# A change to a kernel

A Trainium2 kernel in Tile. Each change is traced through the code before it is run; then its result is given, and at the end why.

## The inputs

From the reference program:

~~~python
D_MODEL = 1024
BATCH = 1
SEQ = 2048
DEPTH = 2
N_MIXERS = 4
CONV_WIDTH = 3
CONV_DIM = D_MODEL
DIL_WINDOWS = (128, 512, 2048)
DIL_RATES = (1, 4, 16)
DIL_HEADS = 8
DIL_HEAD_DIM = D_MODEL // DIL_HEADS
DIL_DIM = DIL_HEADS * DIL_HEAD_DIM
SWA_HALF = 128
SWA_Q_HEADS = 16
SWA_KV_HEADS = 4
SWA_HEAD_DIM = 64
SWA_DIM = SWA_Q_HEADS * SWA_HEAD_DIM
DIFF_HEADS = 8
DIFF_HEAD_DIM = D_MODEL // (2 * DIFF_HEADS)
DIFF_DIM = DIFF_HEADS * 2 * DIFF_HEAD_DIM
Q_BLOCK = 128
ROPE_THETA = 10000.0
NORM_EPS = 1e-6
SUBLN_EPS = 1e-5
NEG_INF = -1e30
kernel_name = "hybrid_interleaved_bidir_encoder"
_drawn_inputs = setup_inputs
def setup_inputs(seed: int = 0) -> dict:
    key = jax.random.key(seed)
    ks = iter(jax.random.split(key, 32))
    nrm = lambda shape, s: jax.random.normal(next(ks), shape, jnp.float32) * s
    D = D_MODEL
    nA, nB, nC, nD = (_layers_of_type(t) for t in range(N_MIXERS))
    G = len(DIL_RATES)
    swa_in = 2 * SWA_DIM + 2 * SWA_KV_HEADS * SWA_HEAD_DIM
    return dict(
        x=nrm((BATCH, SEQ, D), 1.0),
        c=nrm((BATCH, D), 1.0),
        norm_g=1.0 + nrm((DEPTH, D), 0.02),
        w_mod=nrm((DEPTH, D, 3 * D), 0.5 * D ** -0.5),
        b_mod=nrm((DEPTH, 3 * D), 0.02),
        conv_w_in=nrm((nA, D, 4 * CONV_DIM), D ** -0.5),
        conv_k=nrm((nA, CONV_WIDTH, CONV_DIM), CONV_WIDTH ** -0.5),
        conv_w_out=nrm((nA, CONV_DIM, D), CONV_DIM ** -0.5),
        dil_w_in=nrm((nB, D, (2 * G + 2) * DIL_DIM), D ** -0.5),
        dil_w_out=nrm((nB, DIL_DIM, D), DIL_DIM ** -0.5),
        swa_w_in=nrm((nC, D, swa_in), D ** -0.5),
        swa_sink=nrm((nC, SWA_Q_HEADS), 1.0),
        swa_w_out=nrm((nC, SWA_DIM, D), SWA_DIM ** -0.5),
        diff_w_in=nrm((nD, D, 4 * DIFF_DIM), D ** -0.5),
        diff_lambda=nrm((nD, 4, DIFF_HEAD_DIM), 0.1),
        diff_subln_g=1.0 + nrm((nD, 2 * DIFF_HEAD_DIM), 0.02),
        diff_w_out=nrm((nD, DIFF_DIM, D), DIFF_DIM ** -0.5),
        final_g=1.0 + nrm((D,), 0.02),
    )
def setup_inputs(seed=0):
    import zlib
    import numpy as np
    out = dict(_drawn_inputs(seed))
    spreads = {}
    factors = {'norm_g': 5.216, 'final_g': 2.87}
    for name, (base, spread) in spreads.items():
        noise = np.random.default_rng([zlib.crc32(name.encode()), seed]).standard_normal(out[name].shape)
        drawn = base * np.exp(spread * noise) if base else spread * noise
        out[name] = __import__('jax').numpy.asarray(drawn.astype(out[name].dtype))
    for name, factor in factors.items():
        out[name] = (out[name] * factor).astype(out[name].dtype)
    return out
~~~

## The kernel

This version passes the check below. Parts that the changes do not touch are left out, as marked.

~~~python
import concourse.bass as bass
import concourse.tile as tile
from concourse import mybir
from concourse.masks import make_identity
F32 = mybir.dt.float32
F32R = mybir.dt.float32r
AF = mybir.ActivationFunctionType
ALU = mybir.AluOpType
AX = mybir.AxisListType
PSUM = bass.MemoryType.PSUM
DRAM = bass.MemoryType.DRAM
P = 128
S = 2048
D = 1024
KT = D // P
CH = 512
NCH = S // CH
NH = 8
NG = 3
RATES = (1, 4, 16)
EPS = 1e-6
SCALE = 128.0 ** -0.5
C_C, C_G, C_FG, C_B, C_K, C_END = 0, 8, 24, 32, 80, 104
def build(tc, nc, a):
    V, SC, G, PE, SY = nc.vector, nc.scalar, nc.gpsimd, nc.tensor, nc.sync
    const = tc.alloc_tile_pool(name="const", bufs=1)
    dram = tc.alloc_tile_pool(name="dram", bufs=1, space=DRAM)
    x1_d = [dram.tile([P, KT, CH], F32, name=f"x1_d{c}") for c in range(NCH)]
    q_d = [[dram.tile([P, S], F32, name=f"q_d{h}_{g}") for g in range(NG)] for h in range(NH)]
    k_d = [[dram.tile([P, S], F32, name=f"k_d{h}_{g}") for g in range(NG)] for h in range(NH)]
    z_d = [dram.tile([P, S], F32, name=f"z_d{h}") for h in range(NH)]
    v_d = [dram.tile([S, P], F32, name=f"v_d{h}") for h in range(NH)]
    y_d = [dram.tile([P, S], F32, name=f"y_d{h}") for h in range(NH)]
    st_d = [dram.tile([2, NG, S], F32, name=f"st_d{h}") for h in range(NH)]
    al_d = [dram.tile([NG, S], F32, name=f"al_d{h}") for h in range(NH)]
    sm = const.tile([P, C_END], F32, name="sm")
    SY.dma_start(out=sm, in_=a["small"])
    ident = const.tile([P, P], F32, name="ident")
    make_identity(nc, ident)
    ones = const.tile([P, P], F32, name="ones")
    V.memset(ones, 1.0)
    sc = const.tile([P, KT], F32, name="sc")
    SC.activation(out=sc, in_=sm[:, C_C:C_C + KT], func=AF.Silu)
    mod = const.tile([P, 48], F32, name="mod")
    amul = const.tile([P, 2 * KT], F32, name="amul")
    tl = const.tile([P, KT], F32, name="tl")
    ps_mm = tc.alloc_tile_pool(name="ps_mm", bufs=7, space=PSUM)
    ps_s = tc.alloc_tile_pool(name="ps_s", bufs=1, space=PSUM)
    def mod_cols(pool, layer, j0, bufs, kb):
        n = 4 * P
        acc = pool.tile([P, n], F32, name="macc", bufs=1)
        for k0 in range(0, KT, kb):
            w = pool.tile([P, kb, n], F32, name="mw", bufs=bufs)
            SY.dma_start(out=w, in_=a["w_mod"][layer, k0 * P:(k0 + kb) * P, j0 * P:j0 * P + n]
                         .rearrange("(k p) n -> p k n", p=P))
            for i in range(kb):
                kt = k0 + i
                if kt == 0:
                    V.tensor_scalar(out=acc, in0=w[:, i, :], scalar1=sc[:, 0:1], scalar2=None, op0=ALU.mult)
                else:
                    V.scalar_tensor_tensor(out=acc, in0=w[:, i, :], scalar=sc[:, kt:kt + 1], in1=acc,
                                           op0=ALU.mult, op1=ALU.add)
        col = layer * 24 + j0
        ps = ps_mm.tile([P, CH], F32, name="mm")
        for j in range(4):
            PE.transpose(out=ps[:, j * P:(j + 1) * P], in_=acc[:, j * P:(j + 1) * P], identity=ident)
        V.tensor_reduce(out=mod[:, col:col + 4], in_=ps.rearrange("p (j k) -> p j k", k=P),
                        op=ALU.add, axis=AX.X)
        V.tensor_tensor(out=mod[:, col:col + 4], in0=mod[:, col:col + 4],
                        in1=sm[:, C_B + col:C_B + col + 4], op=ALU.add)
        if 8 <= j0 < 16:
            o = layer * KT + j0 - 8
            V.scalar_tensor_tensor(out=amul[:, o:o + 4], in0=mod[:, col:col + 4], scalar=1.0,
                                   in1=sm[:, C_G + o:C_G + o + 4], op0=ALU.add, op1=ALU.mult)
    def load_w(w, raws, src, j0=0, ncol=None):
        ncol = ncol or src.shape[-1]
        n = 1024 // src.shape[-1]
        for k0 in range(0, KT, n):
            raw = raws.tile([P, n, src.shape[-1]], F32, name="wraw", bufs=2)
            sl = slice(k0, k0 + n)
            cl = slice(j0, j0 + src.shape[-1])
            SY.dma_start(out=raw, in_=src[:, sl, :])
            SC.copy(out=w[:, 0, sl, cl], in_=raw)
            G.tensor_tensor(out=w[:, 1, sl, cl], in0=raw, in1=w[:, 0, sl, cl].bitcast(F32), op=ALU.subtract)
    def load_pair(wpool, s0, s1=None):
        w = wpool.tile([P, 2, KT, 2 * P], F32R, name="w", bufs=2)
        load_w(w, wpool, s0)
        if s1 is not None:
            load_w(w, wpool, s1, P)
        return w
    def gemm(ps, lhs, rhs, kts=range(KT), start=True, stop=True):
        n = len(kts)
        for i, kt in enumerate(kts):
            for j, (l, r) in enumerate(((0, 0), (0, 1), (1, 0))):
                PE.matmul(ps, lhs(l, kt), rhs(r, kt), start=start and i == 0 and j == 0,
                          stop=stop and i == n - 1 and j == 2)
    def w_of(w, j=0):
        return lambda l, kt: w[:, l, kt, j * P:(j + 1) * P]
    def h_of(slot, lo=0, n=None):
        hi = lo + (n or slot.shape[-1])
        return lambda r, kt: slot[:, r, kt, lo:hi]
    def split(hi, lo, src):
        SC.copy(out=hi, in_=src)
        V.tensor_tensor(out=lo, in0=src, in1=hi.bitcast(F32), op=ALU.subtract)
    def rstd_pe(pool, xs, n):
        ps = ps_s.tile([P, CH], F32, name="ss")
        for kt, x in enumerate(xs):
            sq = pool.tile([P, CH], F32, name="sq", bufs=2)[:, 0:n]
            SC.activation(out=sq, in_=x, func=AF.Square)
            PE.matmul(ps[:, 0:n], ones, sq, start=kt == 0, stop=kt == KT - 1)
        return rstd_ps(pool, ps, n)
    def rstd_of(pool, acc, n):
        ps = ps_s.tile([P, CH], F32, name="ss")
        PE.matmul(ps[:, 0:n], ones, acc[:, 0:n], start=True, stop=True)
        return rstd_ps(pool, ps, n)
    def rstd_ps(pool, ps, n):
        var = pool.tile([P, CH], F32, name="var", bufs=1)[:, 0:n]
        r = pool.tile([P, CH], F32, name="rstd", bufs=1)[:, 0:n]
        V.tensor_scalar(out=var, in0=ps[:, 0:n], scalar1=1.0 / D, scalar2=EPS, op0=ALU.mult, op1=ALU.add)
        SC.activation(out=r, in_=var, func=AF.Sqrt)
        V.reciprocal(out=r, in_=r)
        V.scalar_tensor_tensor(out=var, in0=var, scalar=-0.5, in1=r, op0=ALU.mult, op1=ALU.mult)
        V.tensor_tensor(out=var, in0=var, in1=r, op=ALU.mult)
        V.scalar_tensor_tensor(out=r, in0=var, scalar=1.5, in1=r, op0=ALU.add, op1=ALU.mult)
        return r
    class SumSq:
        def __init__(self, pool, n):
            self.pool, self.n = pool, n
            self.acc = pool.tile([P, CH], F32, name="acc", bufs=2)[:, 0:n]
            self.first = True
        def add(self, x):
            if self.first:
                SC.activation(out=self.acc, in_=x, func=AF.Square)
                self.first = False
                return
            sq = self.pool.tile([P, CH], F32, name="sq", bufs=1)[:, 0:self.n]
            SC.activation(out=sq, in_=x, func=AF.Square)
            V.tensor_tensor(out=self.acc, in0=self.acc, in1=sq, op=ALU.add)
    def modulate(slot, xs, r, layer):
        for kt in range(KT):
            x = xs[kt]
            o = layer * KT + kt
            am = amul[:, o:o + 1]
            sh = mod[:, layer * 24 + kt:layer * 24 + kt + 1]
            hi, lo = slot[:, 0, kt, :], slot[:, 1, kt, :]
            if kt % 2 == 0:
                V.scalar_tensor_tensor(out=x, in0=x, scalar=am, in1=r, op0=ALU.mult, op1=ALU.mult)
                SC.activation(out=hi, in_=x, func=AF.Identity, bias=sh)
                V.scalar_tensor_tensor(out=lo, in0=x, scalar=sh, in1=hi.bitcast(F32), op0=ALU.add, op1=ALU.subtract)
            else:
                G.tensor_tensor(out=x, in0=x, in1=r, op=ALU.mult)
                V.tensor_scalar(out=x, in0=x, scalar1=am, scalar2=sh, op0=ALU.mult, op1=ALU.add)
                SC.copy(out=hi, in_=x)
                G.tensor_tensor(out=lo, in0=x, in1=hi.bitcast(F32), op=ALU.subtract)
    def load_xs(pool, src, o, n, w=None):
        xs = []
        for kt in range(KT):
            x = pool.tile([P, w or CH], F32, name="xk" if w is None else "xh", bufs=10 if w is None else KT)[:, 0:n]
            SY.dma_start(out=x, in_=src[:, kt, o:o + n])
            xs.append(x)
        return xs
    def norm(pool, slot, xs, layer):
        n = slot.shape[-1]
        s = SumSq(pool, n)
        for x in xs:
            s.add(x)
        modulate(slot, xs, rstd_of(pool, s.acc, n), layer)
    wp = tc.alloc_tile_pool(name="wp", bufs=2, side="right")
    hp = tc.alloc_tile_pool(name="hA", bufs=1, side="right")
    st = tc.alloc_tile_pool(name="st", bufs=1)
    NA = 342
    hA = []
    xs0 = load_xs(st, a["x"], 0, NA)
    r0 = rstd_pe(st, xs0, NA)
    wA = [load_pair(wp, a["w0"][0], a["w0"][1])]
    for j0 in (0, 8, 4, 12):
        mod_cols(st, 0, j0, 3, 2)
    for i in range(3):
        s = hp.tile([P, 2, KT, NA], F32R, name=f"hA{i}")
        if i == 0:
            modulate(s, xs0, r0, 0)
        else:
            xs0 = load_xs(st, a["x"], i * NA, NA)
            modulate(s, xs0, rstd_pe(st, xs0, NA), 0)
        hA.append(s)
    st.release()
    yp = tc.alloc_tile_pool(name="yp", bufs=2)
    bgs = iter([(0, 16), (0, 20), (1, 0), (1, 4), (1, 8), (1, 12), (1, 16), (1, 20)])
    def in_proj(half, hs, ys):
        lp = tc.alloc_tile_pool(name=f"l0{half}", bufs=2)
        T0 = 0 if half == 0 else S // 2
        n_in = [s.shape[-1] for s in hs]
        tot = sum(n_in)
        for e in range(KT):
            t = lp.tile([P, 1028], F32, name="t")
            if half == 0:
                V.memset(t[:, 0:1], 0.0)
                w = wA.pop() if wA else load_pair(wp, a["w0"][4 * e], a["w0"][4 * e + 1])
            else:
                V.tensor_copy(out=t[:, 0:1], in_=tl[:, e:e + 1])
                V.memset(t[:, tot + 1:tot + 2], 0.0)
                w = load_pair(wp, a["w0"][4 * e], a["w0"][4 * e + 1])
            o = 0
            for s, n in zip(hs, n_in):
                pc = ps_mm.tile([P, CH], F32, name="mm")[:, 0:n]
                gemm(pc, w_of(w, 0), h_of(s))
                px = ps_mm.tile([P, CH], F32, name="mm")[:, 0:n]
                gemm(px, w_of(w, 1), h_of(s))
                cg = lp.tile([P, CH], F32, name="cg")[:, 0:n]
                SC.copy(out=cg, in_=pc)
                V.tensor_tensor(out=t[:, 1 + o:1 + o + n], in0=px, in1=cg, op=ALU.mult)
                o += n
            if half == 0:
                V.tensor_copy(out=tl[:, e:e + 1], in_=t[:, S // 2:S // 2 + 1])
            w = load_pair(wp, a["w0"][4 * e + 2], a["w0"][4 * e + 3])
            o = 0
            for s, n in zip(hs, n_in):
                n = min(n, S // 2 - o)
                pz = ps_mm.tile([P, CH], F32, name="mm")[:, 0:n]
                gemm(pz, w_of(w, 0), h_of(s, 0, n))
                pb = ps_mm.tile([P, CH], F32, name="mm")[:, 0:n]
                gemm(pb, w_of(w, 1), h_of(s, 0, n))
                u = lp.tile([P, CH], F32, name="u")[:, 0:n]
                SC.activation(out=u, in_=pz, func=AF.Silu)
                V.tensor_tensor(out=u, in0=pb, in1=u, op=ALU.mult)
                cv = lp.tile([P, CH], F32, name="cv")[:, 0:n]
                kc = [sm[:, C_K + q * KT + e:C_K + q * KT + e + 1] for q in range(3)]
                SC.activation(out=cv, in_=t[:, o:o + n], func=AF.Copy, scale=kc[0])
                V.scalar_tensor_tensor(out=cv, in0=t[:, o + 1:o + 1 + n], scalar=kc[1], in1=cv,
                                       op0=ALU.mult, op1=ALU.add)
                V.scalar_tensor_tensor(out=cv, in0=t[:, o + 2:o + 2 + n], scalar=kc[2], in1=cv,
                                       op0=ALU.mult, op1=ALU.add)
                V.tensor_tensor(out=cv, in0=cv, in1=u, op=ALU.mult)
                for c in range(2):
                    lo, hi = max(o, c * CH), min(o + n, (c + 1) * CH)
                    if lo < hi:
                        sl = slice(lo - c * CH, hi - c * CH)
                        split(ys[c][:, 0, e, sl], ys[c][:, 1, e, sl], cv[:, lo - o:hi - o])
                o += n
            if e % 2:
                mod_cols(lp, *next(bgs), 2, 1)
        lp.release()
    def y_tile():
        return yp.tile([P, 2, KT, CH], F32R, name="y")
    ys = [y_tile(), y_tile()]
    in_proj(0, hA, ys)
    hp.release()
    hp = tc.alloc_tile_pool(name="hB", bufs=2, side="right")
    op = tc.alloc_tile_pool(name="oA", bufs=1)
    hB = []
    for pd in range(KT // 2):
        w = load_pair(wp, a["wo0"][2 * pd], a["wo0"][2 * pd + 1])
        for c in range(2):
            for j in range(2):
                d = 2 * pd + j
                x = op.tile([P, CH], F32, name="xo", bufs=2)
                SY.dma_start(out=x, in_=a["x"][:, d, c * CH:(c + 1) * CH])
                ps = ps_mm.tile([P, CH], F32, name="mm")
                gemm(ps, w_of(w, j), h_of(ys[c]))
                V.scalar_tensor_tensor(out=x, in0=ps, scalar=mod[:, 16 + d:17 + d], in1=x,
                                       op0=ALU.mult, op1=ALU.add)
                SY.dma_start(out=x1_d[c][:, d, :], in_=x)
        if pd < 2:
            s = hp.tile([P, 2, KT, CH], F32R, name="hB")
            norm(op, s, load_xs(op, a["x"], (pd + 2) * CH, CH), 0)
            hB.append(s)
    op.release()
    ys = [y_tile(), y_tile()]
    in_proj(1, hB, ys)
    hp.release()
    hp = tc.alloc_tile_pool(name="hC", bufs=2, side="right")
    op = tc.alloc_tile_pool(name="oB", bufs=1)
    h1 = {}
    for c in (2, 3):
        xs = load_xs(op, a["x"], c * CH, CH)
        ss = SumSq(op, CH)
        for pd in range(KT // 2):
            w = load_pair(wp, a["wo0"][2 * pd], a["wo0"][2 * pd + 1])
            for j in range(2):
                d = 2 * pd + j
                ps = ps_mm.tile([P, CH], F32, name="mm")
                gemm(ps, w_of(w, j), h_of(ys[c - 2]))
                V.scalar_tensor_tensor(out=xs[d], in0=ps, scalar=mod[:, 16 + d:17 + d], in1=xs[d],
                                       op0=ALU.mult, op1=ALU.add)
                SY.dma_start(out=x1_d[c][:, d, :], in_=xs[d])
                ss.add(xs[d])
            if c == 2 and pd in (0, 2):
                cc = pd // 2
                h1[cc] = hp.tile([P, 2, KT, CH], F32R, name="hC")
                for lo in (0, CH // 2):
                    norm(op, h1[cc][:, :, :, lo:lo + CH // 2], load_xs(op, x1_d[cc], lo, CH // 2, CH // 2), 1)
        r = rstd_of(op, ss.acc, CH)
        h1[c] = y_tile()
        modulate(h1[c], xs, r, 1)
    def z_part(w, pr, cs):
        for c in cs:
            for j in range(2):
                ps = ps_mm.tile([P, CH], F32, name="mm")
                gemm(ps, w_of(w, j), h_of(h1[c]))
                zs = op.tile([P, CH], F32, name="xk", bufs=10)
                SC.activation(out=zs, in_=ps, func=AF.Silu)
                SY.dma_start(out=z_d[2 * pr + j][:, c * CH:(c + 1) * CH], in_=zs)
    wz = [load_pair(wp, a["wz"][0], a["wz"][1]), load_pair(wp, a["wz"][2], a["wz"][3])]
    z_part(wz[0], 0, (0, 1, 2))
    z_part(wz[1], 1, (0, 1, 2))
    z_part(wz[0], 0, (3,))
    z_part(wz[1], 1, (3,))
    for pr in (2, 3):
        z_part(load_pair(wp, a["wz"][2 * pr], a["wz"][2 * pr + 1]), pr, range(NCH))
    op.release()
    l1 = tc.alloc_tile_pool(name="l1", bufs=1)
    cos = l1.tile([P, S], F32, name="cos")
    sin = l1.tile([P, S], F32, name="sin")
    SY.dma_start(out=cos, in_=a["cos"])
    SY.dma_start(out=sin, in_=a["sin"])
    l1v = tc.alloc_tile_pool(name="l1v", bufs=1)
    for p in range(NCH):
        w = load_pair(wp, a["wv"][p])
        for c in range(NCH):
            vt = l1v.tile([P, 4, 2 * P], F32, name="vt", bufs=2)
            for tb in range(0, 4, 2):
                ps = ps_mm.tile([P, CH], F32, name="mm")
# ... lines 323 to 330 left out
    l1r = tc.alloc_tile_pool(name="l1r", bufs=2)
    for hd in range(NH):
        for g in range(NG):
# ... lines 334 to 337 left out
            Rs = [l1r.tile([P, S], F32, name=f"R{j}", bufs=1) for j in range(2)]
            for c in (3, 2, 0, 1):
                cs = slice(c * CH, (c + 1) * CH)
                for j in range(2):
                    ps = ps_mm.tile([P, CH], F32, name="mm")
                    gemm(ps, w_of(w, j), h_of(h1[c]))
                    sw = l1r.tile([P, CH], F32, name="sw", bufs=1)
                    SC.copy(out=sw[0:64], in_=ps[64:128])
                    SC.copy(out=sw[64:128], in_=ps[0:64])
                    m1 = l1r.tile([P, CH], F32, name="m1", bufs=1)
                    V.tensor_tensor(out=m1, in0=ps, in1=cos[:, cs], op=ALU.mult)
                    G.tensor_tensor(out=sw, in0=sw, in1=sin[:, cs], op=ALU.mult)
                    V.tensor_tensor(out=Rs[j].rearrange("p (r j) -> p j r", r=r)[:, c * n:(c + 1) * n, :],
                                    in0=m1.rearrange("p (j r) -> p j r", r=r),
                                    in1=sw.rearrange("p (j r) -> p j r", r=r), op=ALU.add)
            SY.dma_start(out=q_d[hd][g], in_=Rs[0])
            SY.dma_start(out=k_d[hd][g], in_=Rs[1])
    l1r.release()
    l1.release()
    yp.release()
    hp.release()
    wp.release()
    ps_s.release()
    ps_mm.release()
    LAG = 38
    UN = 24
    sl2 = tc.alloc_tile_pool(name="sl2", bufs=1)
    qkp = tc.alloc_tile_pool(name="qkp", bufs=2)
    at = tc.alloc_tile_pool(name="at", bufs=2, side="right")
    ps_t = tc.alloc_tile_pool(name="ps_t", bufs=3, space=PSUM)
    ps_o = tc.alloc_tile_pool(name="ps_o", bufs=2, space=PSUM)
    ps_q = tc.alloc_tile_pool(name="ps_q", bufs=3, space=PSUM, side="right")
    mask = at.tile([P, 7 * P], F32, name="mask", bufs=1)
    SY.dma_start(out=mask, in_=a["mask"])
    NB = (16, 4, 1)
    stats, qk, prs, als, vts, zts, Os, po_now, aqs, pts = {}, {}, {}, {}, {}, {}, {}, {}, {}, {}
    def block(g, b):
        res, i = divmod(b, NB[g])
        base = res * (S // RATES[g])
        if g == 2:
            return base, [(base, b)], 6 * P
        last = S // RATES[g] - P
        vi = i if g == 0 else 4 * i + res
        step = 1 if g == 0 else 4
        chunks = [(base + max(0, i * P - 64), vi), (base + min(last, i * P + 64), vi + step)]
        return base + i * P, chunks, (2 if i == 0 else 4 if i == NB[g] - 1 else 0) * P
    def load_qk(hd, g, u):
        if u == 0:
            qk[hd, g] = [qkp.tile([P, S], F32, name=n) for n in ("q", "k")]
            SY.dma_start(out=qk[hd, g][0], in_=q_d[hd][g])
            SY.dma_start(out=qk[hd, g][1], in_=k_d[hd][g])
    def pass1(hd, g, u):
        if u == 0 and g == 0:
            stats[hd] = at.tile([P, NG, 2, 16], F32, name="stat")
        q, k = qk[hd, g]
        stat = stats[hd]
        pq = ps_q.tile([P, 2, 2 * P], F32, name="pq")
        pr = at.tile([P, 2, 2 * P], F32, name="pr", bufs=LAG + 2)
        prs[hd, g, u] = pr
        for j in range(2):
            b = 2 * u + j
            q0, chunks, mcol = block(g, b)
            n = len(chunks) * P
            if n == P or chunks[1][0] - chunks[0][0] == P:
                PE.matmul(pq[:, j, 0:n], q[:, q0:q0 + P], k[:, chunks[0][0]:chunks[0][0] + n], start=True, stop=True)
            else:
                for ci, (kk, _) in enumerate(chunks):
                    PE.matmul(pq[:, j, ci * P:(ci + 1) * P], q[:, q0:q0 + P], k[:, kk:kk + P], start=True, stop=True)
            V.tensor_tensor_reduce(out=pr[:, j, 0:n], in0=pq[:, j, 0:n], in1=mask[:, mcol:mcol + n],
                                   scale=-SCALE, scalar=3.0e38, op0=ALU.add, op1=ALU.min,
                                   accum_out=stat[:, g, 0, b:b + 1])
            SC.activation(out=pr[:, j, 0:n], in_=pr[:, j, 0:n], func=AF.Exp, scale=-1.0,
                          bias=stat[:, g, 0, b:b + 1], accum_out=stat[:, g, 1, b:b + 1])
    def exchange_a(hd):
        stat = stats.pop(hd)
        pst = ps_t.tile([P, 2, 2, P], F32, name="pt").rearrange("p a b q -> p (a b q)")
        PE.transpose(out=pst[0:96, 0:P], in_=stat.rearrange("p g s b -> p (g s b)"), identity=ident)
        sT = at.tile([96, P], F32, name="sT", bufs=1)
        SC.copy(out=sT[0:32].rearrange("p (r a) -> p r a", r=16),
                in_=pst[0:32, 0:P].rearrange("p (a r) -> p r a", r=16))
        SC.copy(out=sT[32:64].rearrange("p (b a) -> p b a", b=4),
                in_=pst[32:64, 0:P].rearrange("p (a b) -> p b a", b=4))
        SC.copy(out=sT[64:96], in_=pst[64:96, 0:P])
        for s_ in range(2):
            SY.dma_start(out=st_d[hd][s_, 0].rearrange("(r i a) -> i r a", r=16, a=8),
                         in_=sT[16 * s_:16 * s_ + 16].rearrange("p (r a) -> p r a", r=16))
            for res in range(4):
                p0 = 32 + 16 * s_ + 4 * res
                SY.dma_start(out=st_d[hd][s_, 1].rearrange("(b r i a) -> r i b a", b=4, r=4, a=32)[res],
                             in_=sT[p0:p0 + 4].rearrange("p (b a) -> p b a", b=4))
            SY.dma_start(out=st_d[hd][s_, 2].rearrange("(r a) -> r a", a=P), in_=sT[64 + 16 * s_:64 + 16 * s_ + 16])
    def exchange_b(hd):
        al = at.tile([P, 2, NG, 16], F32, name="al", bufs=1)
        SY.dma_start(out=al, in_=st_d[hd].rearrange("s g (q t) -> q s g t", t=16))
        nm = at.tile([P, 16], F32, name="nm", bufs=1)
        V.tensor_tensor(out=nm, in0=al[:, 0, 0, :], in1=al[:, 0, 1, :], op=ALU.min)
        V.tensor_tensor(out=nm, in0=nm, in1=al[:, 0, 2, :], op=ALU.min)
        ex = at.tile([P, NG, 16], F32, name="ex", bufs=1)
        for g in range(NG):
            V.tensor_tensor(out=ex[:, g, :], in0=nm, in1=al[:, 0, g, :], op=ALU.subtract)
        SC.activation(out=ex, in_=ex, func=AF.Exp)
        V.tensor_tensor(out=al[:, 1], in0=al[:, 1], in1=ex, op=ALU.mult)
        V.tensor_tensor(out=nm, in0=al[:, 1, 0, :], in1=al[:, 1, 1, :], op=ALU.add)
        V.tensor_tensor(out=nm, in0=nm, in1=al[:, 1, 2, :], op=ALU.add)
        V.reciprocal(out=nm, in_=nm)
        for g in range(NG):
            V.tensor_tensor(out=ex[:, g, :], in0=ex[:, g, :], in1=nm, op=ALU.mult)
        SY.dma_start(out=al_d[hd].rearrange("g (q t) -> q g t", t=16), in_=ex)
    def exchange_c(hd):
        aT = at.tile([16, NG, P], F32, name="aT", bufs=1)
        SY.dma_start(out=aT[:, 0, :].rearrange("p (r a) -> p r a", r=16),
                     in_=al_d[hd][0].rearrange("(r i a) -> i r a", r=16, a=8))
# ... lines 450 to 452 left out
        SY.dma_start(out=aT[:, 2, :], in_=al_d[hd][2].rearrange("(r a) -> r a", a=P))
        aQ = at.tile([16, 2, P], F32, name="aQ", bufs=1)
        V.tensor_copy(out=aQ[:, 0, :].rearrange("p (a r) -> p r a", r=16),
                      in_=aT[:, 0, :].rearrange("p (r a) -> p r a", r=16))
        V.tensor_copy(out=aQ[:, 1, :].rearrange("p (a b) -> p b a", b=4),
                      in_=aT[:, 1, :].rearrange("p (b a) -> p b a", b=4))
        aqs[hd] = (aQ, aT)
    def exchange_d(hd):
        aQ, aT = aqs.pop(hd)
        pa = ps_t.tile([P, 2, 2, P], F32, name="pt").rearrange("p a b q -> p (a b q)")
        for g in range(NG):
            PE.transpose(out=pa[:, 16 * g:16 * g + 16], in_=aQ[:, g, :] if g < 2 else aT[:, 2, :],
                         identity=ident[0:16, 0:16])
        als[hd] = at.tile([P, NG * 16], F32, name="alq")
        V.tensor_copy(out=als[hd], in_=pa[:, 0:48])
    def load_v(hd, g, u):
        if u:
            return
        vt = at.tile([P, 20, P], F32, name="v")
# ... lines 472 to 483 left out
        vts[hd, g] = vt
    def scale(hd, g, u):
        pr, al = prs[hd, g, u], als[hd]
        n = P if g == 2 else 2 * P
        for j in range(2):
            b = 2 * u + j
            eng = G if j == 0 and u % 2 == 0 else V
            eng.tensor_scalar(out=pr[:, j, 0:n], in0=pr[:, j, 0:n], scalar1=al[:, 16 * g + b:16 * g + b + 1],
                              scalar2=None, op0=ALU.mult)
    def flip(hd, g, u):
        pr = prs.pop((hd, g, u))
        pt = ps_t.tile([P, 2, 2, P], F32, name="pt")
# ... lines 496 to 499 left out
        ptS = at.tile([P, 2, 2, P], F32, name="ptS", bufs=3)
# ... lines 501 to 505 left out
    def apply(hd, g, u):
        if u == 0 and g == 0:
            Os[hd] = at.tile([P, S], F32, name="O")
        if u == 0 and g == 2:
            zts[hd] = at.tile([P, S], F32, name="zt", bufs=1)
            SY.dma_start(out=zts[hd], in_=z_d[hd])
        vt, ptS = vts[hd, g], pts.pop((hd, g, u))
        if u % 2 == 0:
            po_now[0] = ps_o.tile([P, 4, P], F32, name="po")
# ... lines 515 to 523 left out
        O = Os[hd]
        src = po.rearrange("p b q -> p (b q)")
        if g == 0:
            SC.copy(out=O[:, b4 * P:(b4 + 4) * P], in_=src)
        else:
            n = 4 // NB[g]
            dst = O.rearrange("p (j r) -> p r j", r=RATES[g])[:, b4 // NB[g]:b4 // NB[g] + n, :]
            V.tensor_tensor(out=dst, in0=src.rearrange("p (r j) -> p r j", r=n), in1=dst, op=ALU.add)
    def finish(hd):
        O, zt = Os.pop(hd), zts.pop(hd)
        for c in range(NCH) if hd == NH - 1 else ():
            cs = slice(c * CH, (c + 1) * CH)
            V.tensor_tensor(out=O[:, cs], in0=O[:, cs], in1=zt[:, cs], op=ALU.mult)
            if c == 0:
                split(y0[:, 0, hd, :], y0[:, 1, hd, :], O[:, cs])
        if hd < NH - 1:
            V.tensor_tensor(out=O[:, 0:CH], in0=O[:, 0:CH], in1=zt[:, 0:CH], op=ALU.mult)
            split(y0[:, 0, hd, :], y0[:, 1, hd, :], O[:, 0:CH])
            G.tensor_tensor(out=O[:, CH:], in0=O[:, CH:], in1=zt[:, CH:], op=ALU.mult)
        G.dma_start(out=y_d[hd], in_=O)
    order = [(hd, g, u) for hd in range(NH) for g in range(NG) for u in range(8)]
    def stream(t):
        for what, lag in ((load_qk, -4), (pass1, 0), (load_v, LAG - 8), (scale, LAG - 3), (flip, LAG), (apply, LAG + 1)):
            if 0 <= t - lag < len(order):
                what(*order[t - lag])
        for what, lag in ((exchange_a, 0), (exchange_b, 4), (exchange_c, 8), (exchange_d, 11), (finish, LAG + 3)):
            k = t - (UN - 1) - lag
            if k >= 0 and k % UN == 0 and k // UN < NH:
                what(k // UN)
    y0 = sl2.tile([P, 2, KT, CH], F32R, name="y0")
    for t in range(-4, len(order)):
        stream(t)
    qkp.release()
    ps_q.release()
    wp = tc.alloc_tile_pool(name="wp2", bufs=3)
    ps_m = tc.alloc_tile_pool(name="ps_m", bufs=3, space=PSUM, side="right")
    def wo1(pool, d, bufs):
        w = pool.tile([P, 2, KT, P], F32R, name="wo", bufs=bufs)
        load_w(w, wp, a["wo1"][d])
        return w
    def load_y(slot, pool, c, kts=range(KT)):
        for kt in kts:
            yt = pool.tile([P, CH], F32, name="yt", bufs=1)
            SY.dma_start(out=yt, in_=y_d[kt][:, c * CH:(c + 1) * CH])
            split(slot[:, 0, kt, :], slot[:, 1, kt, :], yt)
    wos = [wo1(wp, d, 3) for d in range(3)]
    early = []
    for t in range(len(order), len(order) + LAG + 4):
        stream(t)
        d, m = divmod(t - len(order), 4)
        if m == 3 and d < 3:
            ps = ps_m.tile([P, CH], F32, name="mo")
            gemm(ps, w_of(wos[d]), h_of(y0), range(KT - 2), stop=False)
            early.append(ps)
    for kt in (KT - 2, KT - 1):
        for d in range(3):
            gemm(early[d], w_of(wos[d]), h_of(y0), [kt], start=False, stop=kt == KT - 1)
    at.release()
    ps_o.release()
    ps_t.release()
    ps_m2 = tc.alloc_tile_pool(name="ps_m2", bufs=4, space=PSUM)
    ps_s = tc.alloc_tile_pool(name="ps_s2", bufs=1, space=PSUM)
    wp3 = tc.alloc_tile_pool(name="wp3", bufs=5, side="right")
    o1 = tc.alloc_tile_pool(name="o1", bufs=2, side="right")
    for d in range(3, KT):
        wos.append(wo1(wp3, d, 5))
    def out_chunk(c, lo, n, y, pre=()):
        xs = load_xs(o1, x1_d[c], lo, n)
        ss = SumSq(o1, n)
        for d in range(KT):
            if d < len(pre):
                ps = pre[d]
            else:
                ps = ps_m2.tile([P, CH], F32, name="mo2")[:, 0:n]
                gemm(ps, w_of(wos[d]), h_of(y, lo, n))
            V.scalar_tensor_tensor(out=xs[d], in0=ps, scalar=mod[:, 40 + d:41 + d], in1=xs[d],
                                   op0=ALU.mult, op1=ALU.add)
            ss.add(xs[d])
        r = rstd_of(o1, ss.acc, n)
        for d in range(KT):
            V.scalar_tensor_tensor(out=xs[d], in0=xs[d], scalar=sm[:, C_FG + d:C_FG + d + 1],
                                   in1=r, op0=ALU.mult, op1=ALU.mult)
            SY.dma_start(out=a["out"][:, d, c * CH + lo:c * CH + lo + n], in_=xs[d])
    out_chunk(0, 0, CH, y0, early)
    for c in range(1, NCH):
        y = o1.tile([P, 2, KT, CH], F32R, name="y1", bufs=2)
        load_y(y, o1, c)
        for lo, n in ([(0, CH)] if c < NCH - 1 else [(0, CH // 2), (CH // 2, CH // 2)]):
            out_chunk(c, lo, n, y)
    for p_ in (o1, wp3, ps_s, ps_m2, ps_m, wp, sl2, dram, const):
        p_.release()
def kernel(x, c, norm_g, w_mod, b_mod, conv_w_in, conv_k, conv_w_out, dil_w_in, dil_w_out,
           swa_w_in, swa_sink, swa_w_out, diff_w_in, diff_lambda, diff_subln_g, diff_w_out, final_g):
    import numpy as np
    import concourse.bacc as bacc
    from concourse.bass_utils import run_bass_kernel_spmd
    con = np.ascontiguousarray
    x, c, norm_g, w_mod, b_mod = (np.asarray(t) for t in (x, c, norm_g, w_mod, b_mod))
    conv_w_in, conv_k, conv_w_out = (np.asarray(t) for t in (conv_w_in, conv_k, conv_w_out))
    dil_w_in, dil_w_out, final_g = (np.asarray(t) for t in (dil_w_in, dil_w_out, final_g))
    def tiles(w, n=P):
        return con(w.reshape(KT, P, -1, n).transpose(2, 1, 0, 3))
    arrays = {}
    arrays["x"] = con(x[0].reshape(S, KT, P).transpose(2, 1, 0))
    cols = np.concatenate([c.reshape(-1, P), norm_g.reshape(-1, P), final_g.reshape(-1, P),
                           b_mod.reshape(-1, P), conv_k.reshape(-1, P)], axis=0)
    arrays["small"] = con(cols.T)
    arrays["w_mod"] = con(w_mod)
    wi = tiles(conv_w_in[0]).reshape(4, KT, P, KT, P)
    arrays["w0"] = con(wi[[1, 2, 3, 0]].transpose(1, 0, 2, 3, 4)).reshape(4 * KT, P, KT, P)
    arrays["wo0"] = tiles(conv_w_out[0])
    wd = tiles(dil_w_in[0])
    wq = wd[0:24].reshape(NG, NH, P, KT, P)
    wk = wd[24:48].reshape(NG, NH, P, KT, P)
    arrays["wqk"] = con(np.stack([wq, wk], axis=2).transpose(1, 0, 2, 3, 4, 5)).reshape(48, P, KT, P)
    arrays["wv"] = tiles(con(dil_w_in[0][:, 6144:7168]), 2 * P)
    arrays["wz"] = con(wd[56:64])
    arrays["wo1"] = tiles(dil_w_out[0])
    inv = (10000.0 ** (-np.arange(0, P, 2, dtype=np.float64) / P)).astype(np.float32)
    ang = np.arange(S, dtype=np.float32)[:, None] * inv[None, :]
    cs, sn = np.cos(ang).T, np.sin(ang).T
    arrays["cos"] = con(np.concatenate([cs, cs], axis=0))
    arrays["sin"] = con(np.concatenate([-sn, sn], axis=0))
    qi = np.arange(P)[:, None]
    ki = np.arange(P)[None, :]
    band = lambda off: np.where(np.abs(ki + off - qi) <= 64, 0.0, -1e30).astype(np.float32)
    left, right, mid = band(-64), band(64), band(0)
    first = np.where(ki < 64, mid, np.float32(-1e30))
    last = np.where(ki >= 64, mid, np.float32(-1e30))
    arrays["mask"] = con(np.concatenate([left, right, first, right, left, last, mid], axis=1))
    nc = bacc.Bacc("TRN2", target_bir_lowering=False, num_devices=1)
    aps = {}
    for n, v in arrays.items():
        aps[n] = nc.dram_tensor(f"in_{n}", v.shape, F32, kind="ExternalInput").ap()
    aps["out"] = nc.dram_tensor("out", (P, KT, S), F32, kind="ExternalOutput").ap()
    with tile.TileContext(nc) as tc:
        build(tc, nc, aps)
    r = run_bass_kernel_spmd(nc, [{f"in_{n}": v for n, v in arrays.items()}], core_ids=[0])
    out = np.asarray(r.results[0]["out"]).reshape(P, KT, S)
    return con(out.transpose(2, 1, 0)).reshape(1, S, D)
~~~

## The check

Each version is built for the chip and then run in the instruction-level simulator with its race detector on. The run must end, and the outputs must be finite and agree with the reference within bounds. A version can fail by a data race, a semaphore race, a deadlock, NaN or inf, wrong values, a read of memory that it has not written, or a refusal by the build. The simulator fills memory that was never written with NaN and refuses most reads of bytes that still belong to an earlier tile. Tile gives a tile its slot at its first write; tiles of one tag take their slots in the order in which the code first writes them, while other ready work may be reordered; a deadlock over slots is found when the kernel is built. The race detector takes semaphore waits and drains, with what follows from them, as order. Queue order serves between TensorE's matmuls and transposes, except in the row-tile case below; on another engine it does not order a compute instruction's write after an earlier compute instruction's read, whatever the distance. It also counts as data races, when nothing orders them, two engines on one PSUM bank and 32-partition quadrant, reads included; two matmuls from different row tiles of one tiling mode into one bank and quadrant; and two Pool instructions in which different Q7 cores both read or both write the same 16 partitions, the cores being counted from each operand's start partition. A wait on an engine's compute instruction covers its earlier compute instructions. Most reads of SBUF or PSUM bytes last written under another tensor's name are refused, padding included.

## Change 1, to the kernel above

~~~diff
--- before.py
+++ after.py
@@ -46,34 +46,43 @@
     tl = const.tile([P, KT], F32, name="tl")
     ps_mm = tc.alloc_tile_pool(name="ps_mm", bufs=7, space=PSUM)
     ps_s = tc.alloc_tile_pool(name="ps_s", bufs=1, space=PSUM)
-    def mod_cols(pool, layer, j0, bufs, kb):
+    def mod_cols(pool, layer, j0, bufs, kb, on_pe=False):
         n = 4 * P
+        ps = ps_mm.tile([P, CH], F32, name="mm")
         acc = pool.tile([P, n], F32, name="macc", bufs=1)
+        row = ps_mm.tile([P, CH], F32, name="mm") if on_pe else None
         for k0 in range(0, KT, kb):
             w = pool.tile([P, kb, n], F32, name="mw", bufs=bufs)
             SY.dma_start(out=w, in_=a["w_mod"][layer, k0 * P:(k0 + kb) * P, j0 * P:j0 * P + n]
                          .rearrange("(k p) n -> p k n", p=P))
             for i in range(kb):
                 kt = k0 + i
-                if kt == 0:
+                if on_pe:
+                    PE.matmul(row[0:1, :], sc[:, kt:kt + 1], w[:, i, :], start=kt == 0, stop=kt == KT - 1)
+                elif kt == 0:
                     V.tensor_scalar(out=acc, in0=w[:, i, :], scalar1=sc[:, 0:1], scalar2=None, op0=ALU.mult)
                 else:
                     V.scalar_tensor_tensor(out=acc, in0=w[:, i, :], scalar=sc[:, kt:kt + 1], in1=acc,
                                            op0=ALU.mult, op1=ALU.add)
         col = layer * 24 + j0
-        ps = ps_mm.tile([P, CH], F32, name="mm")
-        for j in range(4):
-            PE.transpose(out=ps[:, j * P:(j + 1) * P], in_=acc[:, j * P:(j + 1) * P], identity=ident)
-        V.tensor_reduce(out=mod[:, col:col + 4], in_=ps.rearrange("p (j k) -> p j k", k=P),
-                        op=ALU.add, axis=AX.X)
-        V.tensor_tensor(out=mod[:, col:col + 4], in0=mod[:, col:col + 4],
-                        in1=sm[:, C_B + col:C_B + col + 4], op=ALU.add)
+        if on_pe:
+            SC.copy(out=acc[0:1, :], in_=row[0:1, :])
+            for j in range(4):
+                PE.transpose(out=ps[:, j:j + 1], in_=acc[0:1, j * P:(j + 1) * P], identity=ident[0:1, 0:1])
+            V.tensor_tensor(out=mod[:, col:col + 4], in0=ps[:, 0:4],
+                            in1=sm[:, C_B + col:C_B + col + 4], op=ALU.add)
+        else:
+            for j in range(4):
+                PE.transpose(out=ps[:, j * P:(j + 1) * P], in_=acc[:, j * P:(j + 1) * P], identity=ident)
+            V.tensor_reduce(out=mod[:, col:col + 4], in_=ps.rearrange("p (j k) -> p j k", k=P),
+                            op=ALU.add, axis=AX.X)
+            V.tensor_tensor(out=mod[:, col:col + 4], in0=mod[:, col:col + 4],
+                            in1=sm[:, C_B + col:C_B + col + 4], op=ALU.add)
         if 8 <= j0 < 16:
             o = layer * KT + j0 - 8
             V.scalar_tensor_tensor(out=amul[:, o:o + 4], in0=mod[:, col:col + 4], scalar=1.0,
                                    in1=sm[:, C_G + o:C_G + o + 4], op0=ALU.add, op1=ALU.mult)
-    def load_w(w, raws, src, j0=0, ncol=None):
-        ncol = ncol or src.shape[-1]
+    def load_w(w, raws, src, j0=0, eng=None):
         n = 1024 // src.shape[-1]
         for k0 in range(0, KT, n):
             raw = raws.tile([P, n, src.shape[-1]], F32, name="wraw", bufs=2)
@@ -81,12 +90,12 @@
             cl = slice(j0, j0 + src.shape[-1])
             SY.dma_start(out=raw, in_=src[:, sl, :])
             SC.copy(out=w[:, 0, sl, cl], in_=raw)
-            G.tensor_tensor(out=w[:, 1, sl, cl], in0=raw, in1=w[:, 0, sl, cl].bitcast(F32), op=ALU.subtract)
-    def load_pair(wpool, s0, s1=None):
+            (eng or G).tensor_tensor(out=w[:, 1, sl, cl], in0=raw, in1=w[:, 0, sl, cl].bitcast(F32), op=ALU.subtract)
+    def load_pair(wpool, s0, s1=None, eng=None):
         w = wpool.tile([P, 2, KT, 2 * P], F32R, name="w", bufs=2)
         load_w(w, wpool, s0)
         if s1 is not None:
-            load_w(w, wpool, s1, P)
+            load_w(w, wpool, s1, P, eng)
         return w
     def gemm(ps, lhs, rhs, kts=range(KT), start=True, stop=True):
         n = len(kts)
@@ -109,13 +118,13 @@
             SC.activation(out=sq, in_=x, func=AF.Square)
             PE.matmul(ps[:, 0:n], ones, sq, start=kt == 0, stop=kt == KT - 1)
         return rstd_ps(pool, ps, n)
-    def rstd_of(pool, acc, n):
+    def rstd_of(pool, acc, n, rpool=None, rname="rstd"):
         ps = ps_s.tile([P, CH], F32, name="ss")
         PE.matmul(ps[:, 0:n], ones, acc[:, 0:n], start=True, stop=True)
-        return rstd_ps(pool, ps, n)
-    def rstd_ps(pool, ps, n):
+        return rstd_ps(pool, ps, n, rpool, rname)
+    def rstd_ps(pool, ps, n, rpool=None, rname="rstd"):
         var = pool.tile([P, CH], F32, name="var", bufs=1)[:, 0:n]
-        r = pool.tile([P, CH], F32, name="rstd", bufs=1)[:, 0:n]
+        r = (rpool or pool).tile([P, CH], F32, name=rname, bufs=1)[:, 0:n]
         V.tensor_scalar(out=var, in0=ps[:, 0:n], scalar1=1.0 / D, scalar2=EPS, op0=ALU.mult, op1=ALU.add)
         SC.activation(out=r, in_=var, func=AF.Sqrt)
         V.reciprocal(out=r, in_=r)
@@ -138,7 +147,7 @@
             V.tensor_tensor(out=self.acc, in0=self.acc, in1=sq, op=ALU.add)
     def modulate(slot, xs, r, layer):
         for kt in range(KT):
-            x = xs[kt]
+            x = xs(kt) if callable(xs) else xs[kt]
             o = layer * KT + kt
             am = amul[:, o:o + 1]
             sh = mod[:, layer * 24 + kt:layer * 24 + kt + 1]
@@ -152,13 +161,12 @@
                 V.tensor_scalar(out=x, in0=x, scalar1=am, scalar2=sh, op0=ALU.mult, op1=ALU.add)
                 SC.copy(out=hi, in_=x)
                 G.tensor_tensor(out=lo, in0=x, in1=hi.bitcast(F32), op=ALU.subtract)
-    def load_xs(pool, src, o, n, w=None):
-        xs = []
-        for kt in range(KT):
-            x = pool.tile([P, w or CH], F32, name="xk" if w is None else "xh", bufs=10 if w is None else KT)[:, 0:n]
-            SY.dma_start(out=x, in_=src[:, kt, o:o + n])
-            xs.append(x)
-        return xs
+    def load_x1(pool, src, bufs):
+        x = pool.tile([P, CH], F32, name="xk", bufs=bufs)[:, 0:src.shape[-1]]
+        SY.dma_start(out=x, in_=src)
+        return x
+    def load_xs(pool, src, o, n, bufs):
+        return [load_x1(pool, src[:, kt, o:o + n], bufs) for kt in range(KT)]
     def norm(pool, slot, xs, layer):
         n = slot.shape[-1]
         s = SumSq(pool, n)
@@ -170,17 +178,19 @@
     st = tc.alloc_tile_pool(name="st", bufs=1)
     NA = 342
     hA = []
-    xs0 = load_xs(st, a["x"], 0, NA)
+    xs0 = load_xs(st, a["x"], 0, NA, 16)
     r0 = rstd_pe(st, xs0, NA)
+    mod_cols(st, 0, 0, 3, 2)
+    mod_cols(st, 0, 8, 3, 2, True)
     wA = [load_pair(wp, a["w0"][0], a["w0"][1])]
-    for j0 in (0, 8, 4, 12):
-        mod_cols(st, 0, j0, 3, 2)
+    mod_cols(st, 0, 4, 3, 2)
+    mod_cols(st, 0, 12, 3, 2, True)
     for i in range(3):
         s = hp.tile([P, 2, KT, NA], F32R, name=f"hA{i}")
         if i == 0:
             modulate(s, xs0, r0, 0)
         else:
-            xs0 = load_xs(st, a["x"], i * NA, NA)
+            xs0 = load_xs(st, a["x"], i * NA, NA, 16)
             modulate(s, xs0, rstd_pe(st, xs0, NA), 0)
         hA.append(s)
     st.release()
@@ -242,14 +252,18 @@
         lp.release()
     def y_tile():
         return yp.tile([P, 2, KT, CH], F32R, name="y")
+    rp = tc.alloc_tile_pool(name="rp", bufs=1)
     ys = [y_tile(), y_tile()]
     in_proj(0, hA, ys)
     hp.release()
+    def wo0(pd):
+        return load_pair(wp, a["wo0"][2 * pd], a["wo0"][2 * pd + 1], V)
     hp = tc.alloc_tile_pool(name="hB", bufs=2, side="right")
     op = tc.alloc_tile_pool(name="oA", bufs=1)
     hB = []
+    ss = [SumSq(op, CH) for c in range(2)]
     for pd in range(KT // 2):
-        w = load_pair(wp, a["wo0"][2 * pd], a["wo0"][2 * pd + 1])
+        w = wo0(pd)
         for c in range(2):
             for j in range(2):
                 d = 2 * pd + j
@@ -260,10 +274,12 @@
                 V.scalar_tensor_tensor(out=x, in0=ps, scalar=mod[:, 16 + d:17 + d], in1=x,
                                        op0=ALU.mult, op1=ALU.add)
                 SY.dma_start(out=x1_d[c][:, d, :], in_=x)
+                ss[c].add(x)
         if pd < 2:
             s = hp.tile([P, 2, KT, CH], F32R, name="hB")
-            norm(op, s, load_xs(op, a["x"], (pd + 2) * CH, CH), 0)
+            norm(op, s, load_xs(op, a["x"], (pd + 2) * CH, CH, 9), 0)
             hB.append(s)
+    r01 = [rstd_of(op, ss[c].acc, CH, rp, f"r{c}") for c in range(2)]
     op.release()
     ys = [y_tile(), y_tile()]
     in_proj(1, hB, ys)
@@ -271,11 +287,17 @@
     hp = tc.alloc_tile_pool(name="hC", bufs=2, side="right")
     op = tc.alloc_tile_pool(name="oB", bufs=1)
     h1 = {}
+    XB = 12
+    w = None
     for c in (2, 3):
-        xs = load_xs(op, a["x"], c * CH, CH)
+        xs = load_xs(op, a["x"], c * CH, CH, XB)
         ss = SumSq(op, CH)
-        for pd in range(KT // 2):
-            w = load_pair(wp, a["wo0"][2 * pd], a["wo0"][2 * pd + 1])
+        pds = range(KT // 2) if c == 2 else range(KT // 2 - 1, -1, -1)
+        keep = {} if c == 2 else keep
+        for i, pd in enumerate(pds):
+            w = keep.pop(pd) if pd in keep else wo0(pd)
+            if c == 2 and pd >= KT // 2 - 2:
+                keep[pd] = w
             for j in range(2):
                 d = 2 * pd + j
                 ps = ps_mm.tile([P, CH], F32, name="mm")
@@ -284,11 +306,10 @@
                                        op0=ALU.mult, op1=ALU.add)
                 SY.dma_start(out=x1_d[c][:, d, :], in_=xs[d])
                 ss.add(xs[d])
-            if c == 2 and pd in (0, 2):
-                cc = pd // 2
+            if c == 2 and i in (0, 2):
+                cc = i // 2
                 h1[cc] = hp.tile([P, 2, KT, CH], F32R, name="hC")
-                for lo in (0, CH // 2):
-                    norm(op, h1[cc][:, :, :, lo:lo + CH // 2], load_xs(op, x1_d[cc], lo, CH // 2, CH // 2), 1)
+                modulate(h1[cc], lambda kt: load_x1(op, x1_d[cc][:, kt, :], XB), r01[cc], 1)
         r = rstd_of(op, ss.acc, CH)
         h1[c] = y_tile()
         modulate(h1[c], xs, r, 1)
@@ -297,7 +318,7 @@
             for j in range(2):
                 ps = ps_mm.tile([P, CH], F32, name="mm")
                 gemm(ps, w_of(w, j), h_of(h1[c]))
-                zs = op.tile([P, CH], F32, name="xk", bufs=10)
+                zs = op.tile([P, CH], F32, name="xk", bufs=XB)
                 SC.activation(out=zs, in_=ps, func=AF.Silu)
                 SY.dma_start(out=z_d[2 * pr + j][:, c * CH:(c + 1) * CH], in_=zs)
     wz = [load_pair(wp, a["wz"][0], a["wz"][1]), load_pair(wp, a["wz"][2], a["wz"][3])]
@@ -308,6 +329,7 @@
     for pr in (2, 3):
         z_part(load_pair(wp, a["wz"][2 * pr], a["wz"][2 * pr + 1]), pr, range(NCH))
     op.release()
+    rp.release()
     l1 = tc.alloc_tile_pool(name="l1", bufs=1)
     cos = l1.tile([P, S], F32, name="cos")
     sin = l1.tile([P, S], F32, name="sin")
@@ -359,15 +381,16 @@
     wp.release()
     ps_s.release()
     ps_mm.release()
-    LAG = 38
+    LAG = 37
     UN = 24
-    sl2 = tc.alloc_tile_pool(name="sl2", bufs=1)
+    mk = tc.alloc_tile_pool(name="mk", bufs=1)
+    sl2 = tc.alloc_tile_pool(name="sl2", bufs=1, side="right")
     qkp = tc.alloc_tile_pool(name="qkp", bufs=2)
     at = tc.alloc_tile_pool(name="at", bufs=2, side="right")
     ps_t = tc.alloc_tile_pool(name="ps_t", bufs=3, space=PSUM)
     ps_o = tc.alloc_tile_pool(name="ps_o", bufs=2, space=PSUM)
     ps_q = tc.alloc_tile_pool(name="ps_q", bufs=3, space=PSUM, side="right")
-    mask = at.tile([P, 7 * P], F32, name="mask", bufs=1)
+    mask = mk.tile([P, 7 * P], F32, name="mask")
     SY.dma_start(out=mask, in_=a["mask"])
     NB = (16, 4, 1)
     stats, qk, prs, als, vts, zts, Os, po_now, aqs, pts = {}, {}, {}, {}, {}, {}, {}, {}, {}, {}
@@ -392,7 +415,7 @@
         q, k = qk[hd, g]
         stat = stats[hd]
         pq = ps_q.tile([P, 2, 2 * P], F32, name="pq")
-        pr = at.tile([P, 2, 2 * P], F32, name="pr", bufs=LAG + 2)
+        pr = at.tile([P, 2, 2 * P], F32, name="pr", bufs=LAG + 1)
         prs[hd, g, u] = pr
         for j in range(2):
             b = 2 * u + j
@@ -412,7 +435,7 @@
         stat = stats.pop(hd)
         pst = ps_t.tile([P, 2, 2, P], F32, name="pt").rearrange("p a b q -> p (a b q)")
         PE.transpose(out=pst[0:96, 0:P], in_=stat.rearrange("p g s b -> p (g s b)"), identity=ident)
-        sT = at.tile([96, P], F32, name="sT", bufs=1)
+        sT = at.tile([96, P], F32, name="aQ", bufs=1)
         SC.copy(out=sT[0:32].rearrange("p (r a) -> p r a", r=16),
                 in_=pst[0:32, 0:P].rearrange("p (a r) -> p r a", r=16))
         SC.copy(out=sT[32:64].rearrange("p (b a) -> p b a", b=4),
@@ -543,30 +566,35 @@
         G.dma_start(out=y_d[hd], in_=O)
     order = [(hd, g, u) for hd in range(NH) for g in range(NG) for u in range(8)]
     def stream(t):
-        for what, lag in ((load_qk, -4), (pass1, 0), (load_v, LAG - 8), (scale, LAG - 3), (flip, LAG), (apply, LAG + 1)):
+        units = ((load_qk, -4), (pass1, 0), (load_v, LAG - 8), (scale, LAG - 3), (flip, LAG), (apply, LAG + 1))
+        heads = ((exchange_a, 0), (exchange_b, 4), (exchange_c, 8), (exchange_d, 11), (finish, LAG + 3))
+        for what, lag in units[:2]:
             if 0 <= t - lag < len(order):
                 what(*order[t - lag])
-        for what, lag in ((exchange_a, 0), (exchange_b, 4), (exchange_c, 8), (exchange_d, 11), (finish, LAG + 3)):
+        for what, lag in heads:
             k = t - (UN - 1) - lag
             if k >= 0 and k % UN == 0 and k // UN < NH:
                 what(k // UN)
+        for what, lag in units[2:]:
+            if 0 <= t - lag < len(order):
+                what(*order[t - lag])
     y0 = sl2.tile([P, 2, KT, CH], F32R, name="y0")
     for t in range(-4, len(order)):
         stream(t)
     qkp.release()
     ps_q.release()
-    wp = tc.alloc_tile_pool(name="wp2", bufs=3)
+    wp = tc.alloc_tile_pool(name="wp2", bufs=4)
     ps_m = tc.alloc_tile_pool(name="ps_m", bufs=3, space=PSUM, side="right")
     def wo1(pool, d, bufs):
         w = pool.tile([P, 2, KT, P], F32R, name="wo", bufs=bufs)
-        load_w(w, wp, a["wo1"][d])
+        load_w(w, wp, a["wo1"][d], 0, V if d % 2 or d > 3 else G)
         return w
     def load_y(slot, pool, c, kts=range(KT)):
         for kt in kts:
-            yt = pool.tile([P, CH], F32, name="yt", bufs=1)
+            yt = pool.tile([P, CH], F32, name="xk", bufs=12)
             SY.dma_start(out=yt, in_=y_d[kt][:, c * CH:(c + 1) * CH])
             split(slot[:, 0, kt, :], slot[:, 1, kt, :], yt)
-    wos = [wo1(wp, d, 3) for d in range(3)]
+    wos = [wo1(wp, d, 4) for d in range(4)]
     early = []
     for t in range(len(order), len(order) + LAG + 4):
         stream(t)
@@ -583,12 +611,12 @@
     ps_t.release()
     ps_m2 = tc.alloc_tile_pool(name="ps_m2", bufs=4, space=PSUM)
     ps_s = tc.alloc_tile_pool(name="ps_s2", bufs=1, space=PSUM)
-    wp3 = tc.alloc_tile_pool(name="wp3", bufs=5, side="right")
+    wp3 = tc.alloc_tile_pool(name="wp3", bufs=4, side="right")
     o1 = tc.alloc_tile_pool(name="o1", bufs=2, side="right")
-    for d in range(3, KT):
-        wos.append(wo1(wp3, d, 5))
+    for d in range(4, KT):
+        wos.append(wo1(wp3, d, 4))
     def out_chunk(c, lo, n, y, pre=()):
-        xs = load_xs(o1, x1_d[c], lo, n)
+        xs = load_xs(o1, x1_d[c], lo, n, 12)
         ss = SumSq(o1, n)
         for d in range(KT):
             if d < len(pre):
@@ -610,7 +638,7 @@
         load_y(y, o1, c)
         for lo, n in ([(0, CH)] if c < NCH - 1 else [(0, CH // 2), (CH // 2, CH // 2)]):
             out_chunk(c, lo, n, y)
-    for p_ in (o1, wp3, ps_s, ps_m2, ps_m, wp, sl2, dram, const):
+    for p_ in (o1, wp3, ps_s, ps_m2, ps_m, wp, sl2, mk, dram, const):
         p_.release()
 def kernel(x, c, norm_g, w_mod, b_mod, conv_w_in, conv_k, conv_w_out, dil_w_in, dil_w_out,
            swa_w_in, swa_sink, swa_w_out, diff_w_in, diff_lambda, diff_subln_g, diff_w_out, final_g):
~~~

### Trace

1. The hunks, in order.
- mod_cols: `ps` is declared early. The `on_pe` branch uses a second "mm" bank `row`, `acc[0:1]`, and K=1 transposes into columns 0 to 3.
- load_w/load_pair: `ncol` goes and `eng` chooses V or G for the low part.
- rstd_of/rstd_ps: the result may live in another pool and under another tag.
- modulate: `xs` may be callable. load_x1/load_xs: tag "xk" with `bufs` passed in; "xh" disappears.
- Start: 16 "xk" slots; the mod_cols calls are reordered around the first weight load.
- Pool `rp` is new, with tags r0 and r1. `wo0` passes V.
- oA: `ss = [SumSq(op, CH) for c in range(2)]`, `ss[c].add(x)`, and `r01` after the loop; "xk" takes 9 slots.
- oB: XB = 12, chunk 3 runs backwards with kept weights, and h1[0], h1[1] are modulated with `r01`.
- z_part: "xk" takes XB slots. `rp.release()` follows `op.release()`.
- Attention: LAG 37, "pr" LAG+1, mask in `mk`, sl2 on the right, sT under tag "aQ", heads placed before the late units.
- Tail: four weights in wp2 and four in wp3, "yt" becomes "xk" with 12 slots, final release list.

2. mod_cols on PE. `row[0:1, :]` receives eight matmuls with K=128, M=1, N=512: one 2 KiB bank, start at kt 0, stop at kt 7. `SC.copy` fills `acc[0:1, :]`. Each transpose reads [1,128] with `ident[0:1, 0:1]` and writes one [128,1] fp32 column. Could a later transpose's start destroy column 0? The PSUM page says `first_mm` clears bits and leaves data, so all four columns hold data when V reads `ps[:, 0:4]`. All four use row tile 0. The addition has one PSUM input. Legal and correct.

3. load_w. `load_w(w, wpool, s1, P, eng)` matches (w, raws, src, j0, eng). The V subtraction has both inputs starting at partition 0 and writes F32R, the form `split` also has. For 256-wide `wv`, n=4 and `cl` is 0:256. Closed.

4. Pool order. Left stack: const, yp, rp, then lp or oA or oB. `op.release()` comes before `rp.release()`, and yp goes later. Later, left is mk then qkp/wp2, right is sl2, at, then wp3, o1; the final list unwinds both sides. No inversion.

5. Space, against about 208 KiB. const is 416+512+512+32+192+64+32 = 1760.
- oA: 1760 + 65536 (y) + 4096 (rp) + 40960 (wp) + 65536 (hB) + 32768 (xo 4096, xk 18432, sq 2048, acc 4096, var 2048, rstd 2048) = 210656.
- oB: 1760 + 65536 + 4096 + 40960 + 65536 + 34816 (xk 24576, sq 2048, acc 4096, var 2048, rstd 2048) = 212704. Before, the pool held xk 20480 and xh 8192 without rp: also 212704.
- Tail with wp2 beside at: 1760 + 3584 + 40960 + 32768 + 133376 = 212448.
- Last phase: 1760 + 3584 + 40960 + 32768 + 32768 + 100352 = 212192.

All fit, narrowly.

6. oA, tag "acc". SumSq still has `self.acc = pool.tile([P, CH], F32, name="acc", bufs=2)`. Slots are given at first write.
- pd=0, c=0, d=0: `ss[0].add(x)` takes the `self.first` branch, and Square writes ss[0].acc: slot 0.
- pd=0, c=1, d=0: ss[1].acc is first written: slot 1.
- pd=0, after both c: `if pd < 2` runs `norm(op, s, load_xs(...), 0)`. Inside, `s = SumSq(pool, n)` with pool = op makes a third "acc" tile, first written by the Square of x[0].

Which slot can it get? ss[0].acc is still accessed by the adds of pd 1, 2 and 3 and by `r01 = [rstd_of(op, ss[c].acc, ...)]` after the loop. ss[1].acc likewise. Neither is released before those run.

7. Can the scheduler run the later adds ahead of norm and free a slot that way? Each later add needs `sq = self.pool.tile(..., name="sq", bufs=1)`. Tiles of one tag are first written in code order, and norm's seven sq tiles (kt 1 to 7) come before pd=1's.
- norm's sq for kt=1 can be written, as it depends only on x[1] and a free slot.
- Its reader is `V.tensor_tensor(out=self.acc, in0=self.acc, in1=sq)`, which needs norm's acc to have been written.
- norm's acc waits for slot 0 or 1.
- So sq stays held, norm's sq for kt=2 cannot start, and pd=1's sq for `ss[0].add` stands behind it.
- `rstd_of` on ss[0].acc needs the pd=1..3 adds.

The circle is: norm.acc → release of ss[0].acc → pd=1 add → sq slot → norm's kt=1 add → norm.acc. Reordering other work does not open it.

8. oB, same tags. Chunk 2 has one SumSq, and h1[0], h1[1] are modulated without norm, so at most two accs are live. Kept weights: for c=2, keep holds pd 2 and 3, matching two "w" slots; c=3 pops 3, then 2, and only afterwards loads 1 and 0. "xk": eight chunk tiles plus four rotating loads in 12 slots. The lambda's `cc` is used at once. Closed.

9. Attention. "pr" at step t: units t-37 to t-1 are held, plus the new one, making 38 = LAG+1; `flip` of t-37 comes later in that step and does not need the new tile. exchange_d(0) is at t=23+11=34, the same step as scale(0,0,0) (LAG-3=34), and heads now run before it, so `als[0]` exists. sT and aQ share one slot: exchange_a at 23 is finished with sT by its DMAs, exchange_c at 31 writes aQ, exchange_d at 34 reads it, and the next sT comes at 47. finish(0) at 63 follows the last apply at 61. The left-out lines of flip, load_v and apply are not judged.

10. Tail. Four "wo" slots in wp2 hold d 0 to 3 and four in wp3 hold d 4 to 7, eight weights in eight slots. "xk" carries yt and xs in turn: each yt dies at its split, xs holds eight of 12. No circle.

11. Weighing. The one fault found is the third live "acc" tile in oA against `bufs=2`, locked by the single "sq" slot. It does not depend on timing, and slots are resolved while the kernel is built, ahead of any simulated value. The forecast is a deadlock over slots reported by the build at norm's first Square for pd=0.

Verdict before the run: it deadlocks (chance of passing: 3 in 100).

### Result

The version deadlocked.

~~~text
DeadlockException: Deadlock detected!
Tile xk_3912 (needed by I-3913, InstDMACopy from kernel.py::166) is waiting for a slot of tag 'xk' (without tag= or offset=, a tile's tag is its name) of pool 'oA' (bufs=9); all of that tag's slots are held by xk_3695, xk_3697, xk_3699, xk_3701, xk_3703, xk_3705, xk_3707, xk_3709, xk_3910.
Tile acc_3711 (needed by I-3712, InstActivation from kernel.py::142) is waiting for a slot of tag 'acc' (without tag= or offset=, a tile's tag is its name) of pool 'oA' (bufs=2); all of that tag's slots are held by acc_3559, acc_3560.
Tile sq_3716 (needed by I-3717, InstActivation from kernel.py::146) is waiting for a slot of tag 'sq' (without tag= or offset=, a tile's tag is its name) of pool 'oA' (bufs=1); all of that tag's slots are held by sq_3713.
Tile xo_3845 (needed by I-3846, InstDMACopy from kernel.py::271) is waiting for a slot of tag 'xo' (without tag= or offset=, a tile's tag is its name) of pool 'oA' (bufs=2); all of that tag's slots are held by xo_3781, xo_3813.
Tile wraw_4538 (needed by I-4539, InstDMACopy from kernel.py::91) is waiting for a slot of tag 'wraw' (without tag= or offset=, a tile's tag is its name) of pool 'wp' (bufs=2); all of that tag's slots are held by wraw_4406, wraw_4410.
Tile w_4405 (needed by I-4408, InstTensorCopy from kernel.py::92) is waiting for a slot of tag 'w' (without tag= or offset=, a tile's tag is its name) of pool 'wp' (bufs=2); all of that tag's slots are held by w_4124, w_4290.
Tile mm_4167 (needed by I-4168, InstMatmult from kernel.py::104) is waiting for a slot of tag 'mm' (without tag= or offset=, a tile's tag is its name) of pool 'ps_mm' (bufs=7); all of that tag's slots are held by mm_3847, mm_3879, mm_3998, mm_4030, mm_4062, mm_4094, mm_4135.
If the tiles on a line above must be live at the same time, raise bufs= for their tag or give some of them another tag.
  line 687, in kernel: with tile.TileContext(nc) as tc:
~~~

## Trying a fix

Steps 6 and 7 found this fault. The message's `acc_3711` is norm's accumulator, `acc_3559` and `acc_3560` are the two of `ss`, and `sq_3713` fills the only "sq" slot. Pool oA needs three "acc" slots; oB and o1 keep two, having no room for a third.

~~~diff
--- before.py
+++ after.py
@@ -136,5 +136,5 @@
         def __init__(self, pool, n):
             self.pool, self.n = pool, n
-            self.acc = pool.tile([P, CH], F32, name="acc", bufs=2)[:, 0:n]
+            self.acc = pool.tile([P, CH], F32, name="acc", bufs=AB)[:, 0:n]
             self.first = True
         def add(self, x):
@@ -262,4 +262,5 @@
     op = tc.alloc_tile_pool(name="oA", bufs=1)
     hB = []
+    AB = 3
     ss = [SumSq(op, CH) for c in range(2)]
     for pd in range(KT // 2):
@@ -289,4 +290,5 @@
     h1 = {}
     XB = 12
+    AB = 2
     w = None
     for c in (2, 3):
~~~

`AB` is 3 for every accumulator of oA and 2 from oB on, where `XB` is set. Norm's accumulator takes the third slot, its adds drain "sq", and the second norm reuses that slot. oA grows by 2048 to 212704 bytes of about 212,800, the total that oB already reached in the passing kernel. What remains is a fault in later phases that the deadlock hid; the trace's counts there hold, so a pass is likely. Chance of passing: 85 in 100.

The patched version passed the check.

The run confirms that a third "acc" slot in `oA` opens the circle and that the rest of change 1 passes as patched; nothing was run on a chip. This is a cure: three live accumulators get three slots, with no ordering added. It gives up no part of the change, only 2048 bytes in `oA`. `AB` is read at each `SumSq` call, so later pools rely on `AB = 2`.

## Why change 1 failed

The rule that decides the case comes from the check's text and the message: tiles of one tag share its `bufs` slots, and first writes go in code order, so a tile that waits also holds back the later tiles of its tag.

In the earlier kernel `oA` held only norm's SumSq, and `oB` held the chunk's plus norm's, so two slots were enough.

On a chip. The build stops while the instructions are being ordered, so no program exists and nothing reaches a chip.

The trace in hindsight. Step 6 decided it by counting three live "acc" tiles against two slots, and step 7 closed the circle through the single "sq" slot. The byte sums of step 5 recount correctly from the printed tiles; for `at`, step 5 also assumes that left-out lines add no tile. Step 9 leaves the left-out lines of `flip`, `load_v` and `apply` unjudged. The first failure came before those parts could be tested; the patched version keeps the same LAG, `pr` count, shared "aQ" tag and tail pools, and passes. The trace named no second fault, and the run of the patched version showed none.

To carry over. When a change keeps an accumulator live across a loop whose body calls a helper that allocates the same tag from the same pool, count the tiles live at the helper's first write against `bufs`. Then check whether another tag that the helper and the loop share, such as "sq" here, holds back the later work that would free one.
